# A change to a kernel

A Trainium2 kernel in raw Bass. Each change is traced through the code before it is run; then its result is given, and at the end why.

## The inputs

From the reference program:

~~~python
D_MODEL = 1024
BATCH = 1
SEQ = 256
DEPTH = 1
HEAD_DIM = 64
RMS_EPS = 1e-6
NEG_INF = -1e30
ATTN_SCALE = HEAD_DIM ** -0.5
POOL_WIDTH = 512
POOL_GROUPS = 4
POOL_GROUP_DIM = POOL_WIDTH // POOL_GROUPS
POOL_WINDOWS = (2, 4, 8, 16)
SWA_Q_HEADS = 8
SWA_KV_HEADS = 2
SWA_GROUP = SWA_Q_HEADS // SWA_KV_HEADS
SWA_WINDOW = 128
SWA_BLOCK = 128
SWA_WIDTH = SWA_Q_HEADS * HEAD_DIM
SWA_KV_WIDTH = SWA_KV_HEADS * HEAD_DIM
MOBA_HEADS = 8
MOBA_BLOCK = 256
MOBA_TOPK = 3
MOBA_Q_CHUNK = 64
MOBA_WIDTH = MOBA_HEADS * HEAD_DIM
N_BRANCH = 3
IN_SIZES = (POOL_WIDTH, POOL_WIDTH,
            SWA_WIDTH, SWA_KV_WIDTH, SWA_KV_WIDTH, SWA_WIDTH,
            MOBA_WIDTH, MOBA_WIDTH, MOBA_WIDTH, MOBA_WIDTH,
            N_BRANCH * D_MODEL)
IN_WIDTH = sum(IN_SIZES)
N_FOX_HEADS = 8
N_SB_HEADS = 8
FOX_WIDTH = N_FOX_HEADS * HEAD_DIM
SB_WIDTH = N_SB_HEADS * HEAD_DIM
N_GROUPS = 4
EXPERTS_PER_GROUP = 4
N_EXPERTS = N_GROUPS * EXPERTS_PER_GROUP
TOP_K_EXPERTS = 2
N_MOD = 6
def setup_inputs(seed=0):
    out = dict(first_inputs(seed))
    for name, value in second_inputs(seed + 1).items():
        if name != "x":
            out[name + "_2"] = value
    return out
def setup_inputs(seed=0):
    import zlib
    import numpy as np
    out = dict(_drawn_inputs(seed))
    spreads = {}
    factors = {'sink_logits': 8.0,
     'ada_b_2': 3.33,
     'norm1_g_2': 8.0,
     'b_forget_2': 8.0,
     'norm2_g_2': 5.529,
     'router_group_b_2': 8.0,
     'router_expert_b_2': 8.0,
     'final_g_2': 2.802}
    for name, (base, spread) in spreads.items():
        noise = np.random.default_rng([zlib.crc32(name.encode()), seed]).standard_normal(out[name].shape)
        drawn = base * np.exp(spread * noise) if base else spread * noise
        out[name] = jnp.asarray(drawn.astype(out[name].dtype))
    for name, factor in factors.items():
        out[name] = (out[name] * factor).astype(out[name].dtype)
    return out
~~~

## The kernel

This version passes the check below. Parts that the changes do not touch are left out, as marked.

~~~python
from contextlib import ExitStack
import numpy as np
import concourse.bass as bass
from concourse import mybir
F32 = mybir.dt.float32
F32R = mybir.dt.float32r
I32 = mybir.dt.int32
ALU = mybir.AluOpType
ACT = mybir.ActivationFunctionType
X = mybir.AxisListType.X
LN_EXP, SILU_SET = "natural_log_exp_and_others", "silu_and_others"
P = 128
T = 256
TT = T // P
D = 1024
KD = D // P
HD = 64
W512 = 512
EPS = 1e-6
NEG = -1e30
N_MOD = 6
N_EXPERTS = 16
# ... lines 23 to 25 left out
SLOTS = 64
PAIRS = N_EXPERTS // 2
WINDOWS = (2, 4, 8, 16)
CHUNK = KD * W512
RING = 5
DOUBLED = 4
SPLIT = 4
POOL_FROM = 4
FIRST = ("cv",)
# ... lines 35 to 41 left out
VEC = {}
# ... lines 43 to 48 left out
CON = {}
# ... lines 50 to 72 left out
def plan():
    steps = []
# ... lines 75 to 91 left out
    ada = list(range(2 * N_MOD))
# ... lines 93 to 114 left out
    for name in ("cz", "bz", "az", "ax", "cq", "ck"):
        unit("fm", name, 0)
        if name == "ck":
            unit("mix", 0)
        unit("fm", name, 1)
        if name in ("ax", "ck"):
# ... lines 121 to 127 stand in the diff
    low_due = None
    for n, (u, entering) in enumerate(seq):
        unit_and_heads(u, entering)
# ... lines 131 to 153 left out
    one, two, va, vb = ("wout", 1, 0), ("wout", 1, 1), ("va",), ("vb",)
    def merge_and_out(br, blk):
        first = blk == 1
# ... lines 157 to 220 left out
    for u, n in seq:
# ... lines 222 to 226 left out
        if u == ("tm", "h3", 0):
            steps.append(("y_split_low", "f"))
        if u == ("proj", "f", 0, 1):
            steps.append(("y_split", "s"))
# ... lines 231 to 237 stand in the diff
    steps.append(("scale_router",))
# ... lines 239 to 245 stand in the diff
    unit("logit", 0)
    steps.append(("residual", 0))
    unit("xT", 1, 1)
    unit("pick", 0)
    steps.append(("residual", 1))
    unit("logit", 1)
    steps.append(("scale", 3, 1))
# ... lines 253 to 261 stand in the diff
    split = []
    for s in [s for s in steps if s[0] != "split"]:
        split += [c for c in chunk_of(s) if c[0] != "ada" and c not in split]
    places, before = [], {}
# ... lines 266 to 276 left out
    for m, (place, first_use) in enumerate(places):
        if split[m] in PLACED:
            continue
        for i, q in enumerate(PIECES):
            at = min([place + i * (first_use - place) // (2 * SPLIT)] + [p for p, _ in places[m + 1:m + 2]])
# ... lines 282 to 285 left out
    steps = [x for i, s in enumerate(steps) for x in before.get(i, []) + [s]]
# ... lines 287 to 312 left out
STEPS, CHUNKS = plan()
UNITS = [s[1:] for s in STEPS if s[0] == "unit"]
SILU = ("cz", "bz", "az")
# ... lines 316 to 322 left out
def last_reader(chunk, first=False):
# ... lines 324 to 326 left out
    free, uses, slots, loads = [0] * RING, [0] * RING, [], []
# ... lines 328 to 333 left out
    return slots, loads, uses, sorted((at, s) for s, at in enumerate(free))
SLOTS_OF_CHUNKS, LOADS_OF_SLOT, DENSE_LOADS, SLOTS_LEFT = place_chunks()
# ... lines 336 to 342 left out
SILU_UNITS = [u for u in UNITS if u[0] == "fm" and u[1] in SILU]
SIGMOIDS = [s for s in STEPS if s[0] == "sigmoid"]
NORMS = [s[1:] for s in STEPS if s[0] == "norm"] + [(4, 0), (4, 1)]
HALF_NORMS = [s[1:] for s in STEPS if s[0] == "norm_half"]
XN_NORMS = [s for s in NORMS if s[0] in (0, 2, 3)]
def two_block_kernel(nc, a, out):
# ... lines 349 to 353 left out
    with ExitStack() as ctx:
        def sb(name, shape, dt=F32):
            return ctx.enter_context(nc.sbuf_tensor(name, shape, dt))
        def sem(name):
            return ctx.enter_context(nc.semaphore(name))
# ... lines 359 to 368 left out
        hT, work, mixed, gates, fa_w, fa_hi, x_res, sig, fox_pick = (two_names(n, shape) for n, shape in shared.items())
        as_rounded = lambda ap: bass.AP(rounded[ap.tensor.name], ap.offset, ap.ap)
        was_rounded = lambda ap: as_rounded(ap).bitcast(F32)
# ... lines 372 to 378 left out
        stat = sb("stat", [P, 10, 9])
        hstat = sb("hstat", [P, 2, 12])
        mod = sb("mod", [P, 2 * N_MOD, 4])
        aff = sb("aff", [P, 2, KD])
# ... lines 383 to 394 left out
        xn = gate_tm[:, 0]
        fin_g = sig[:, :, :].rearrange("p h n -> p (h n)")
        fox = sig[0:8, :, :].rearrange("p h n -> p (h n)").rearrange("p (r t) -> p r t", r=4)
        fox_split = sig[0:104, :, :].rearrange("p h n -> p (h n)")[:, 0:384]
        tmp = attn[:, :, :].rearrange("p b n -> p (b n)")[:, D:D + W512]
# ... lines 400 to 407 left out
        pool_x, pool_a, pool_b = (gates[:, n:n + 4, :] for n in (12, 16, 20))
        tm2 = lambda at: work[:, at:at + 1024].rearrange("p (t n) -> p t n", t=TT)
        qm, km, vm, qs = fm4(0), fm4(1024), tm2(2048), fm4(3072)
# ... lines 411 to 432 stand in the diff
            return unit_bank[n % 3] if n < n_late else bank[4 + (n - n_late) % 4]
        cs = lambda name: con[:, CON[name]]
        ident, ones = cs("ident"), cs("ones")
# ... lines 436 to 441 left out
        fin1_loaded = sem("fin1_loaded")
        fin2_loaded = sem("fin2_loaded")
# ... lines 444 to 470 left out
        xn_ready = sem("xn_ready")
        pooled_ready = sem("pooled_ready")
        scores_done = sem("scores_done")
        scores_masked = sem("scores_masked")
# ... lines 475 to 488 left out
        rstd_ready = sem("rstd_ready")
# ... lines 490 to 492 left out
        rounds_ready = sem("rounds_ready")
        dve_chain = sem("dve_chain")
        act_chain = sem("act_chain")
# ... lines 496 to 503 stand in the diff
        combine_ready = sem("combine_ready")
        actT_done = sem("actT_done")
        combT_done = sem("combT_done")
        actT_evicted = sem("actT_evicted")
        slotT_ready = sem("slotT_ready")
        y_high_ready = sem("y_high_ready")
        down_done = sem("down_done")
        gated_ready = sem("gated_ready")
        gated_left = sem("gated_left")
# ... lines 513 to 519 stand in the diff
        def evicted(u):
            return (act_evicted if evictor(u) == "act" else dve_evicted), evict_count(u)
# ... lines 522 to 568 left out
        def _(sp):
# ... lines 570 to 645 left out
            sp.wait_ge(unit_done, UNITS.index(("mix", 1)) + 1)
            load_early(EARLY_PARTS[1:])
            load(0, 0, 0, 1, True)
            sp.wait_ge(scores_masked, 32)
# ... lines 650 to 653 left out
            sp.wait_ge(rounds_ready, 1)
            rounds = sp.value_load(n_rounds[0:1, 0:1], min_val=1, max_val=T // SLOTS)
            with sp.If(rounds > 1):
                with sp.Fori(1, rounds) as r:
# ... lines 658 to 663 stand in the diff
                    sp.wait_ge(out_ready, 2 * t + half + 1)
                    sp.dma_start(out[0][t * P:(t + 1) * P, cols], x_res[:, t, cols]).then_inc(stored, 16)
            sp.wait_ge(stored, 16 * 2 * TT)
        @block.tensor
        def _(pe):
# ... lines 669 to 681 left out
            def wait_piece(n, c, q):
                if last_reader(c, first=True) == n + 1:
                    if low_on_dve(c, q):
                        pe.wait_ge(chunk_split, DVE_LOWS.index((c, q)) + 1)
                    else:
                        pe.wait_ge(chunk_split_pool, POOL_LOWS.index((c, q)) + 1)
# ... lines 688 to 884 left out
            def values(p):
                if p % 4 == 0:
                    pe.wait_ge(*evicted((("tm", "cv", 1), ("bkv",), ("tm", "va", 1), ("tm", "vb", 1))[p // 4]))
# ... lines 888 to 890 left out
                pair = [(h % 2, o_bank[HD * (h % 2):HD * (h % 2) + HD, :], operands(h)[2]) for h in (2 * p, 2 * p + 1)]
                for at, o, v in pair:
                    nc.tensor.matmul(o[:, 0:T], v[0], probT[:, at, 0:T], start=True, stop=False,
                                     skip_group_check=True)
                for at, o, v in pair:
                    last = nc.tensor.matmul(o[:, P:T], v[1], probT[:, at, T:T + P], start=False, stop=True,
                                            skip_group_check=True)
                last.then_inc(o_done, 1)
            def residual(n):
                t, half = n // 2, n % 2
                return nc.tensor.matmul(out_bank[n], ident, x_res[:, t, half * W512:(half + 1) * W512], start=True, stop=True,
                                        skip_group_check=True)
# ... lines 903 to 909 left out
            for s in STEPS:
                if s[0] == "residual":
                    if s[1] == 0:
# ... lines 913 to 921 stand in the diff
                elif s[0] == "unit":
                    unit(n, s[1:], (1,) if begun else (0, 1))
# ... lines 924 to 930 left out
            def scatter(odd, t, half):
                cols = slice(half * W512, (half + 1) * W512)
                for y in (y_high_pair, y_pair):
                    last = nc.tensor.matmul(out_bank[2 * t + half], as_rounded(slotT[odd][:, t * P:(t + 1) * P]),
                                            as_rounded(y[:, cols]), start=False, stop=True, skip_group_check=True)
# ... lines 936 to 963 stand in the diff
                def gate_up(e):
# ... lines 965 to 983 stand in the diff
                for t in range(TT):
                    for half in range(2):
                        last = scatter(1 - odd, t, half)
                last.then_inc(scatter_done, 1)
                pe.wait_ge(act_ready, it * 2 + 1)
                pe.wait_ge(act_ready, it * 2 + 2)
# ... lines 990 to 1000 stand in the diff
                            last = nc.tensor.matmul(gu_bank[e][HD * half:HD * half + HD, :],
                                                    actT[:, k, e * SLOTS:(e + 1) * SLOTS],
                                                    pair_rows(4 + e, odd, k)[:, half * W512:(half + 1) * W512],
                                                    start=k == 0, stop=k == 3, skip_group_check=True)
                    last.then_inc(down_done, 1)
# ... lines 1006 to 1009 left out
            pe.wait_ge(y_ready, rounds * (2 * PAIRS) + 1)
            for t in range(TT):
                scatter(1, t, 0)
            pe.wait_ge(y_ready, rounds * (2 * PAIRS) + 2)
# ... lines 1014 to 1016 left out
        def _(act_e):
            links = [0]
            def link(ins):
                links[0] += 1
                ins.then_inc(act_chain, 1)
                act_e.wait_ge(act_chain, links[0])
# ... lines 1023 to 1142 left out
            def sigmoid(first_tile):
# ... lines 1144 to 1152 left out
            def split(c, q):
# ... lines 1154 to 1158 left out
                if c == ROAMING:
                    if q == 0:
                        act_e.wait_ge(unit_done, last_reader(("proj", "b")))
                    elif q == 2:
                        act_e.wait_ge(*evicted(("proj", "a", 1, 1)))
                elif SPLITS.index(c) >= 2 and q == PIECES[0]:
                    act_e.wait_ge(unit_done, last_reader(SPLITS[SPLITS.index(c) - 2]))
                nc.scalar.activation(as_rounded(high_piece(c, q)), src[:, piece_of(c, q)], ACT.Copy).then_inc(chunk_hi, 1)
            def y_split(br):
                if br == "a":
# ... lines 1169 to 1185 stand in the diff
                nc.scalar.activation(as_rounded(fa_hi[:, :, :]), fa_w[:, :, :], ACT.Copy).then_inc(fa_hi_ready, 1)
            def logf():
                act_e.wait_ge(act_evicted, evict_count(("fa",)))
                link(nc.scalar.activation(fox[:, 1, :], fox[:, 0, :], ACT.Abs))
                link(nc.scalar.activation(fox[:, 2, :], fox[:, 1, :], ACT.Exp, scale=-1.0))
                nc.scalar.activation(fox[:, 1, :], fox[:, 2, :], ACT.Ln, bias=1.0).then_inc(fox_log, 1)
            n = 0
            for s in STEPS:
# ... lines 1194 to 1205 left out
                elif s[0] == "T":
                    turned(2 * s[1])
                    turned(2 * s[1] + 1)
                elif s[0] == "logf":
                    logf()
# ... lines 1211 to 1246 stand in the diff
        def _(pool_e):
            for s in STEPS:
                if s[0] == "split" and not low_on_dve(*s[1:]):
                    _, c, q = s
                    pool_e.wait_ge(chunk_hi, HIGHS.index((c, q)) + 1)
# ... lines 1252 to 1255 left out
        def _(dve):
            v = nc.vector
            links = [0]
            def link(ins):
                links[0] += 1
                ins.then_inc(dve_chain, 1)
                dve.wait_ge(dve_chain, links[0])
# ... lines 1263 to 1267 left out
            v.tensor_tensor(c_wide[:, :, 0], c_tmp[:, 0, :], vec[:, VEC["c"]], ALU.mult).then_inc(c_ready, 1)
            def picks():
# ... lines 1270 to 1274 left out
            def norm_half(n, t):
                s = stat[:, NORMS.index((n, t)), :]
                dve.wait_ge(half_sumsq_ready, HALF_NORMS.index((n, t)) + 1)
                v.tensor_scalar(s[:, 8:9], s[:, 6:7], 1.0 / D, EPS, ALU.mult, ALU.add).then_inc(half_mean_ready, 1)
# ... lines 1279 to 1281 left out
            def scale(n, t):
# ... lines 1283 to 1286 left out
                if (n, t) in HALF_NORMS:
                    dve.wait_ge(half_mean_ready, HALF_NORMS.index((n, t)) + 1)
                    eps = s[:, 8:9]
                v.tensor_scalar(s[:, 1:2], s[:, 0:1], 1.0 / D, eps, ALU.mult, ALU.add).then_inc(ms_ready, 1)
# ... lines 1291 to 1296 left out
                if n == 3:
                    last.then_inc(rstd_ready, 1)
                    return
                link(last)
                rstd = s[:, 7:8]
# ... lines 1302 to 1310 stand in the diff
                        dve.wait_ge(norm_rows_ready, 1)
                        v.scalar_tensor_tensor(xn[:, t, :], x_res[:, t, :], rstd, norm_rows, ALU.mult, ALU.mult)\
                         .then_inc(xn_ready, 1)
# ... lines 1314 to 1316 left out
                    v.tensor_scalar(xn[:, t, :], x_res[:, t, :], rstd, None, ALU.mult).then_inc(xn_ready, 1)
            def unit(n, u):
# ... lines 1319 to 1323 left out
                if kind == "fm":
# ... lines 1325 to 1327 left out
                    v.tensor_tensor(flat(z), b, sig[:, i % 2, :], ALU.mult).then_inc(dve_evicted, 1)
                    return
                dve.wait_ge(unit_done, n + 1)
                if u in HI_UNITS:
                    dve.wait_ge(hi_ready, HI_UNITS.index(u) + 1)
                if kind == "hT" and u[1] == 0:
                    _, _, t, half = u
                    rows, cols = slice(4 * half, 4 * half + 4), slice(t * P, (t + 1) * P)
# ... lines 1336 to 1371 left out
                elif kind == "proj":
# ... lines 1373 to 1377 left out
                    if br not in "cf":
                        link(last)
                        dst, one, two = dict(b="bbc", a="aab", s="ffs")[br]
# ... lines 1381 to 1394 left out
                elif kind == "logit":
                    dve.wait_ge(*evicted(("wout", 2, 1, 1)))
                    last = v.tensor_copy(logit_parts[u[1]], b[:, 0:P])
                elif kind == "pick":
# ... lines 1399 to 1401 left out
                    rstd = stat[:, NORMS.index((3, t)), 7:8]
                    dve.wait_ge(rstd_ready, t + 1)
                    dve.wait_ge(*evicted(("rbias",)))
# ... lines 1405 to 1416 stand in the diff
                dve.wait_ge(*evicted(("fm", "ax", 1)))
                src = pool_x
                for i, w in enumerate(WINDOWS):
# ... lines 1420 to 1431 left out
            def split_low(c, q):
                dve.wait_ge(chunk_hi, HIGHS.index((c, q)) + 1)
# ... lines 1434 to 1436 left out
            def y_split_low(br):
                dve.wait_ge(y_hi, Y_SPLITS.index(br) + 1)
                v.tensor_tensor(as_rounded(y_low[br]), y_low[br], was_rounded(y_high[br]), ALU.subtract).then_inc(y_split_done, 1)
# ... lines 1440 to 1442 left out
            def mods(i):
# ... lines 1444 to 1509 left out
            def logf():
# ... lines 1511 to 1523 left out
                v.tensor_copy(as_rounded(fox_split[HD + 32:HD + 40]), was_rounded(low_at)).then_inc(fox_split_done, 1)
            def ranks(dst, logits, n, scratch):
# ... lines 1526 to 1534 left out
                link(v.tensor_reduce(dst, more, X, ALU.add))
            def scale_router():
                dve.wait_ge(o_done, 16)
# ... lines 1538 to 1543 stand in the diff
                link(v.memset(slotT[1], 0.0))
                v.tensor_copy(as_rounded(slotT[1]), slotT[1]).then_inc(slotT_ready, 1)
            def route():
                dve.wait_ge(*evicted(("pick", 1)))
# ... lines 1548 to 1554 stand in the diff
                 .then_inc(group_shifted, 1)
                rank = rt[:, 150:190].rearrange("p (n e) -> p n e", e=4)
                ranks(rank, logits, fours, 400)
                erank = rank[:, TT:fours]
                top = rt[:, 200:208]
                two = rt[:, 210:242].rearrange("p (n e) -> p n e", e=4)
                v.tensor_scalar(top, rt[:, 150:158], 0.5, None, ALU.is_lt)
# ... lines 1562 to 1567 stand in the diff
                link(v.tensor_tensor(ed, ed, two, ALU.mult))
                link(v.tensor_reduce(esum, ed, X, ALU.add))
                v.reciprocal(gsum, gsum)
                link(v.reciprocal(f, esum))
# ... lines 1572 to 1597 stand in the diff
                    unit(n, s[1:])
# ... lines 1599 to 1618 stand in the diff
                for e in range(2):
# ... lines 1620 to 1645 stand in the diff
                    left = v.tensor_tensor(y_pair[rows, 0:W512], gu_bank[e][0:HD, :], gate_rows[0:HD, 1, 0:W512], ALU.mult)
                    if e == 1:
# ... lines 1648 to 1653 stand in the diff
                    v.tensor_tensor(as_rounded(y_pair[:, cols]), y_pair[:, cols], was_rounded(y_high_pair[:, cols]), ALU.subtract)\
                     .then_inc(y_ready, 1)
# ... lines 1656 to 1663 stand in the diff
                norm(4, t)
def by_partition(w):
    return np.ascontiguousarray(w.reshape(-1, P, w.shape[1]).transpose(1, 0, 2).reshape(P, -1))
def chunk_weights(inp, c):
    if c[0] == "ada":
        w, at = inp["ada_w_2"], c[1] * W512
# ... lines 1670 to 1673 left out
    elif c[0] == "wout":
        w, at = inp[("w_out", "w_out_2")[c[1] - 1]], c[2] * W512
# ... lines 1676 to 1680 left out
    elif c[0] in IN1 or c[0] in IN2:
        w, at = (inp["w_in"], IN1[c[0]]) if c[0] in IN1 else (inp["w_in_2"], IN2[c[0]])
    else:
        w, at = ((inp["w_in"], IN1["gate"]) if c[0][0] == "g" else (inp["w_in_2"], IN2["gate"]))
        at += W512 * int(c[0][1])
    return w[0][:, at:at + W512]
def kernel(**inputs):
# ... lines 1688 to 1690 left out
    columns = lambda v: v.reshape(-1, P).T
# ... lines 1692 to 1719 left out
~~~

## The check

Each version is built for the chip and then run in the instruction-level simulator with its race detector on. The run must end, and the outputs must be finite and agree with the reference within bounds. A version can fail by a data race, a semaphore race, a deadlock, NaN or inf, wrong values, a read of memory that it has not written, or a refusal by the build. The simulator fills memory that was never written with NaN and refuses most reads of bytes that still belong to an earlier tile. The race detector takes semaphore waits and drains, with what follows from them, as order. Queue order serves between TensorE's matmuls and transposes, except in the row-tile case below; on another engine it does not order a compute instruction's write after an earlier compute instruction's read, whatever the distance. It also counts as data races, when nothing orders them, two engines on one PSUM bank and 32-partition quadrant, reads included; two matmuls from different row tiles of one tiling mode into one bank and quadrant; and two Pool instructions in which different Q7 cores both read or both write the same 16 partitions, the cores being counted from each operand's start partition. A wait on an engine's compute instruction covers its earlier compute instructions. Most reads of SBUF or PSUM bytes last written under another tensor's name are refused, padding included.

## Change 1, to the kernel above

~~~diff
--- before.py
+++ after.py
@@ -121,7 +121,7 @@
             some_ada()
         if name == "ax":
             steps += [("picks",), ("pool",)]
-    steps.append(("load_final_g", 0))
+    steps.append(("load_final_g",))
     todo = pairs_of_heads(0)
     seq = [(("fm", "bq", 0), 1), (("fm", "bq", 1), 1), (("bkv",), 1)]
     seq += [(("tm", f"g{i}", t), 2 if (i, t) in ((2, 0), (3, 0), (0, 0)) else 1) for i in (4, 5, 2, 3, 0, 1) for t in range(TT)]
@@ -231,7 +231,7 @@
         if u == ("proj", "f", 1, 0):
             steps.append(("y_split_low", "s"))
     assert not todo
-    steps += [("sigmoid", 8), ("mods", 1), ("load_final_g", 1)]
+    steps += [("sigmoid", 8), ("mods", 1)]
     merge_and_out("s", 2)
     steps += [("norm", 3, 0), ("scale", 3, 0)]
     unit("rbias")
@@ -239,7 +239,7 @@
     unit("wout", 2, 1, 0)
     unit("xT", 0, 0)
     unit("xT", 0, 1)
-    steps += [("norm_half", 3, 1), ("xn", 3, 0), ("zero",)]
+    steps += [("norm_half", 3, 1), ("xn", 3, 0), ("zero",), ("xn_lo", 0)]
     unit("wout", 2, 1, 1)
     steps.append(("norm", 3, 1))
     unit("xT", 1, 0)
@@ -253,9 +253,9 @@
     unit("pick", 1)
     steps += [("xn", 3, 1), ("residual", 2)]
     some_ada()
-    steps.append(("route",))
+    steps += [("route",), ("xn_lo", 1)]
     unit("rank")
-    steps.append(("slots",))
+    steps += [("slots",), ("weigh",)]
     some_ada(mod_only=True)
     steps.append(("residual", 3))
     assert not ada and not ada_due
@@ -411,22 +411,26 @@
         kb2, vb2 = gates[:, 16:20, :], gates[:, 20:24, :].rearrange("p k t -> p (k t)").rearrange("p (t n) -> p t n", t=TT)
         kvs = work[:, 4096:4608]
         soft = mixed[:, 2, 0:3, :].rearrange("p k t -> p (k t)").rearrange("p (b n) -> p b n", b=2)
-        xg = work[:, 0:1024].rearrange("p (k s) -> p k s", k=KD)
-        onehot = work[:, 1024:1280].rearrange("p (t e s) -> p t e s", t=TT, e=2)
-        combine = work[:, 1280:1536].rearrange("p (t e s) -> p t e s", t=TT, e=2)
-        act = work[:, 1536:2048]
-        sil = work[:, 2048:3072].rearrange("p (e f) -> p e f", e=2)
-        actT = work[:, 3072:3584].rearrange("p (k s) -> p k s", k=4)
-        y_pair = work[:, 3584:4608]
+        xg = work[:, 0:2048].rearrange("p (k s) -> p k s", k=KD)
+        onehot = work[:, 2048:2560].rearrange("p (t e s) -> p t e s", t=TT, e=4)
+        act = work[:, 2560:3072]
+        sil = [work[HD:P, 3072:3584], tmp[HD:P, :]]
+        actT = work[:, 3584:4096].rearrange("p (k s) -> p k s", k=4)
+        y_pair = work[:, 4096:5120]
         y_high_pair = x_res[:, 1, :]
-        slotT = [work[:, at:at + T] for at in (4608, 5964)]
-        weight = work[:, 6220:6222]
-        rt = work[:, 4864:5964]
+        slotT = [work[:, at:at + T] for at in (5120, 6136)]
+        rt = work[:, 5376:6136]
+        combine = rt[:, 400:656].rearrange("p (t e s) -> p t e s", t=TT, e=2)
+        weight = work[:, 6392:6394]
+        xn_high = xn
+        xn_low = [fin_g, x_res[:, 0, :]]
+        fin2_g = gates[:, 8:12, :].rearrange("p k t -> p (k t)")
         psum = ctx.enter_context(nc.psum_tensor("psum", [P, 8, W512], F32))
         bank = [psum[:, i, :] for i in range(8)]
         unit_bank, o_bank, score_bank, trans_bank = bank[0:3], bank[3], bank[4:6], bank[6:8]
         out_bank = bank[0:4]
         gu_bank, x_bank = bank[4:6], bank[6:8]
+        FIRST_BANKS = (bank[4], bank[7], bank[5], bank[7])
         norm_rows = psum[:, 4:6, :].rearrange("p h n -> p (h n)")
         n_late = UNITS.index(("wout", 2, 1, 0))
         def unit_bank_of(n):
@@ -496,8 +500,7 @@
         onehot_ready = sem("onehot_ready")
         pos_moved = sem("pos_moved")
         gather_done = sem("gather_done")
-        xg_act = sem("xg_act")
-        xg_dve = sem("xg_dve")
+        xg_ready = [sem(f"xg_ready{q}") for q in range(4)]
         gu_done = sem("gu_done")
         silu_done = sem("silu_done")
         act_ready = sem("act_ready")
@@ -513,7 +516,8 @@
         y_ready = sem("y_ready")
         scatter_done = sem("scatter_done")
         tile_done = sem("tile_done")
-        residuals_done = sem("residuals_done")
+        residual_done = sem("residual_done")
+        xn_lo_ready = sem("xn_lo_ready")
         out_ready = sem("out_ready")
         stored = sem("stored")
         block = ctx.enter_context(nc.Block())
@@ -658,6 +662,8 @@
                     load_some(r * PAIRS, 0, 0, gates_0 + gates_1 + downs)
                     load_some(r * PAIRS + 1, 1, 1, gates_0 + gates_1)
                     load_rest_of_round(r)
+            sp.wait_ge(gu_done, rounds * (2 * PAIRS))
+            sp.dma_start(fin2_g, a["fin2"]).then_inc(fin2_loaded, 16)
             for t in range(TT):
                 for half in range(2):
                     cols = slice(half * W512, (half + 1) * W512)
@@ -913,9 +919,7 @@
                         for m in range(n_late - 3, n_late):
                             pe.wait_ge(*evicted(UNITS[m]))
                     pe.wait_ge(*evicted(("wout", 2, s[1] // 2, 1)))
-                    last = residual(s[1])
-                    if s[1] == 3:
-                        last.then_inc(residuals_done, 1)
+                    residual(s[1]).then_inc(residual_done, 1)
                 if s[0] == "begin":
                     unit(n, s[1:], (0,))
                     begun = True
@@ -936,28 +940,36 @@
                 return last
             def turn_slots(it):
                 pe.wait_ge(combine_ready, it + 1)
-                pe.wait_ge(xg_act, it + 1)
                 for t in range(TT):
                     last = nc.tensor.transpose(x_bank[0][:, t * P:(t + 1) * P],
                                                combine[:, t].rearrange("p e s -> p (e s)"), ident)
                 last.then_inc(combT_done, 1)
-            def gather(it, half, turned=None):
-                pe.wait_ge(onehot_ready, it + 1)
-                if half == 0 and turned is not None:
-                    pe.wait_ge(slotT_ready, turned + 2)
-                for k in range(4):
+            def gather_part(b, q, low):
+                for k in (2 * q, 2 * q + 1):
                     for t in range(TT):
-                        f = (4 * half + k) * P
-                        last = nc.tensor.matmul(x_bank[half][:, k * P:(k + 1) * P], xn[:, t, f:f + P],
-                                                onehot[:, t].rearrange("p e s -> p (e s)"),
-                                                start=t == 0, stop=t == TT - 1)
-                last.then_inc(gather_done, 1)
+                        x = xn_low[t] if low else xn_high[:, t, :]
+                        last = nc.tensor.matmul(b[:, k % 2 * T:(k % 2 + 1) * T], as_rounded(x[:, k * P:(k + 1) * P]),
+                                                as_rounded(onehot[:, t].rearrange("p e s -> p (e s)")),
+                                                start=not low and k == 2 * q and t == 0, stop=low and t == TT - 1,
+                                                skip_group_check=True)
+                return last
+            def gather(b, q):
+                gather_part(b, q, False)
+                gather_part(b, q, True).then_inc(gather_done, 1)
             pe.wait_ge(*evicted(("rank",)))
+            pe.wait_ge(*evicted(("ada", 2 * N_MOD - 1)))
+            pe.wait_ge(onehot_ready, 1)
             pe.wait_ge(xn_ready, len(XN_NORMS))
-            gather(0, 0)
-            gather(0, 1)
+            gather_part(FIRST_BANKS[0], 0, False)
+            gather_part(FIRST_BANKS[1], 1, False)
+            pe.wait_ge(xn_lo_ready, TT)
+            gather_part(FIRST_BANKS[0], 0, True).then_inc(gather_done, 1)
+            gather_part(FIRST_BANKS[1], 1, True).then_inc(gather_done, 1)
+            pe.wait_ge(*evicted(("mod", 2 * N_MOD - 1)))
+            gather(FIRST_BANKS[2], 2)
+            pe.wait_ge(xg_ready[1], 1)
+            gather(FIRST_BANKS[3], 3)
             turn_slots(0)
-            pe.wait_ge(*evicted(("mod", 2 * N_MOD - 1)))
             pe.wait_ge(rounds_ready, 1)
             rounds = pe.value_load(n_rounds[0:1, 0:1], min_val=1, max_val=T // SLOTS)
             def expert_pair(it, before, odd):
@@ -965,19 +977,18 @@
                     pair_loaded(pe, 2 * e, it, before, odd)
                     pair_loaded(pe, 2 * e + 1, it, before, odd)
                     for k in range(KD):
-                        if (e, k) == (0, 0):
-                            pe.wait_ge(xg_act, it + 1)
-                        if (e, k) == (0, 4):
-                            pe.wait_ge(xg_dve, it + 1)
+                        if e == 0 and k % 2 == 0:
+                            pe.wait_ge(xg_ready[k // 2], before + 1)
                         for half in range(2):
                             last = nc.tensor.matmul(gu_bank[e][HD * half:HD * half + HD, :],
-                                                    xg[:, k, e * SLOTS:(e + 1) * SLOTS],
+                                                    xg[:, k, (2 * odd + e) * SLOTS:(2 * odd + e + 1) * SLOTS],
                                                     pair_rows(2 * e + half, odd, k),
                                                     start=k == 0, stop=k == KD - 1, skip_group_check=True)
                     last.then_inc(gu_done, 1)
                 pe.wait_ge(gated_ready, it * 2 + 1)
                 gate_up(0)
-                gather(it + 1, 0, it)
+                pe.wait_ge(slotT_ready, it + 2)
+                turn_slots(it + 1)
                 pe.wait_ge(gated_ready, it * 2 + 2)
                 gate_up(1)
                 pe.wait_ge(y_ready, it * 2 + 2)
@@ -990,11 +1001,18 @@
                 for k in range(4):
                     last = nc.tensor.transpose(gu_bank[1][:, k * P:(k + 1) * P], act[:, k * P:(k + 1) * P], ident)
                 last.then_inc(actT_done, 1)
-                gather(it + 1, 1)
+                if odd:
+                    pe.wait_ge(onehot_ready, before + 2)
+                    gather(x_bank[1], 0)
+                    pe.wait_ge(slotT_ready, it + 3)
+                    gather(x_bank[0], 1)
                 pe.wait_ge(actT_evicted, it + 1)
                 for e in range(2):
-                    if e == 1:
-                        turn_slots(it + 1)
+                    if odd and e == 1:
+                        pe.wait_ge(xg_ready[0], before + 2)
+                        gather(x_bank[1], 2)
+                        pe.wait_ge(xg_ready[1], before + 2)
+                        gather(x_bank[0], 3)
                     pair_loaded(pe, 4 + e, it, before, odd)
                     for k in range(4):
                         for half in range(2):
@@ -1169,17 +1187,12 @@
                     act_e.wait_ge(*evicted(("mix", 1)))
                 act_e.wait_ge(o_evicted, dict(a=4, c=4, b=8, f=12, s=16)[br])
                 nc.scalar.activation(as_rounded(y_high[br]), y_low[br], ACT.Copy).then_inc(y_hi, 1)
-            def load_final_g(i):
-                if i == 0:
-                    act_e.wait_ge(*evicted(SILU_UNITS[-1]))
-                    act_e.dma_start(fin_g, a["fin1"]).then_inc(fin1_loaded, 16)
-                else:
-                    act_e.wait_ge(scores_done, 12)
-                    act_e.wait_ge(scores_masked, 24)
-                    act_e.dma_start(fin_g, a["fin2"]).then_inc(fin2_loaded, 16)
+            def load_final_g():
+                act_e.wait_ge(*evicted(SILU_UNITS[-1]))
+                act_e.dma_start(fin_g, a["fin1"]).then_inc(fin1_loaded, 16)
             def xn_scaled(n, t):
                 act_e.wait_ge(rstd_ready, t + 1)
-                nc.scalar.activation(xn[:, t, :], x_res[:, t, :], ACT.Identity,
+                nc.scalar.activation(as_rounded(xn_high[:, t, :]), x_res[:, t, :], ACT.Identity,
                                      scale=stat[:, NORMS.index((n, t)), 7:8]).then_inc(xn_ready, 1)
             def fa_split():
                 act_e.wait_ge(small_loaded, 16 * 3)
@@ -1211,36 +1224,41 @@
                 elif s[0] == "route":
                     act_e.wait_ge(group_shifted, 1)
                     nc.scalar.activation(rt[:, 100:140], rt[:, 100:140], ACT.Exp).then_inc(group_exp, 1)
-            def xg_half(it):
-                act_e.wait_ge(gather_done, it * 2 + 1)
-                for k in range(4):
-                    last = nc.scalar.activation(xg[:, k, :], x_bank[0][:, k * P:(k + 1) * P], ACT.Identity,
-                                                scale=aff[:, 1, k:k + 1],
-                                                bias=mod[:, 6:8, :].rearrange("p c j -> p (c j)")[:, k:k + 1])
-                last.then_inc(xg_act, 1)
-            xg_half(0)
+            def xg_phase(group, q, b):
+                act_e.wait_ge(gather_done, group * 4 + q + 1)
+                for k in (2 * q, 2 * q + 1):
+                    last = nc.scalar.activation(xg[:, k, :], b[:, k % 2 * T:(k % 2 + 1) * T], ACT.Identity,
+                                                scale=aff[:, 1, k:k + 1], bias=mod[:, 6 + k // 4, k % 4:k % 4 + 1])
+                last.then_inc(xg_ready[q], 1)
+            for q in range(3):
+                xg_phase(0, q, FIRST_BANKS[q])
             nc.scalar.preload_act_table_set(SILU_SET)
             act_e.wait_ge(rounds_ready, 1)
             rounds = act_e.value_load(n_rounds[0:1, 0:1], min_val=1, max_val=T // SLOTS)
             with act_e.Fori(0, rounds) as r:
-                with act_e.Fori(0, PAIRS) as pair:
-                    it = r * PAIRS + pair
-                    for e in range(2):
-                        act_e.wait_ge(gu_done, it * 2 + e + 1)
-                        nc.scalar.activation(sil[HD:P, e, :], gu_bank[e][0:HD, :], ACT.Silu).then_inc(silu_done, 1)
-                    act_e.wait_ge(actT_done, it + 1)
-                    nc.scalar.activation(actT.rearrange("p k s -> p (k s)"), gu_bank[1], ACT.Copy)\
-                      .then_inc(actT_evicted, 1)
-                    xg_half(it + 1)
-                    act_e.wait_ge(scatter_done, it + 1)
-                    for half in range(2):
-                        cols = slice(half * W512, (half + 1) * W512)
-                        if half == 0:
-                            act_e.wait_ge(gated_ready, it * 2 + 3)
-                            act_e.wait_ge(gated_left, it + 1)
-                        else:
-                            act_e.wait_ge(gated_ready, it * 2 + 4)
-                        nc.scalar.activation(as_rounded(y_high_pair[:, cols]), y_pair[:, cols], ACT.Copy).then_inc(y_high_ready, 1)
+                with act_e.Fori(0, PAIRS // 2) as two_pairs:
+                    for odd in range(2):
+                        it = r * PAIRS + two_pairs * 2 + odd
+                        group = r * (PAIRS // 2) + two_pairs + 1
+                        for e in range(2):
+                            act_e.wait_ge(gu_done, it * 2 + e + 1)
+                            nc.scalar.activation(sil[e], gu_bank[e][0:HD, :], ACT.Silu).then_inc(silu_done, 1)
+                        act_e.wait_ge(actT_done, it + 1)
+                        nc.scalar.activation(actT.rearrange("p k s -> p (k s)"), gu_bank[1], ACT.Copy)\
+                          .then_inc(actT_evicted, 1)
+                        if odd:
+                            xg_phase(group, 0, x_bank[1])
+                            xg_phase(group, 2, x_bank[1])
+                        act_e.wait_ge(scatter_done, it + 1)
+                        for half in range(2):
+                            cols = slice(half * W512, (half + 1) * W512)
+                            if half == 0:
+                                act_e.wait_ge(gated_ready, it * 2 + 3)
+                                act_e.wait_ge(gated_left, it + 1)
+                            else:
+                                act_e.wait_ge(gated_ready, it * 2 + 4)
+                            nc.scalar.activation(as_rounded(y_high_pair[:, cols]), y_pair[:, cols], ACT.Copy)\
+                              .then_inc(y_high_ready, 1)
             for t in range(TT):
                 norm(4, t)
         @block.gpsimd
@@ -1302,9 +1320,10 @@
                 if n in (1, 4):
                     dve.wait_ge(fin1_loaded if n == 1 else fin2_loaded, 16)
                     x = x_res[:, t, :] if n == 1 else psum[:, 2 * t:2 * t + 2, :].rearrange("p h n -> p (h n)")
+                    g = fin_g if n == 1 else fin2_g
                     for half in range(2):
                         cols = slice(half * W512, (half + 1) * W512)
-                        v.scalar_tensor_tensor(x_res[:, t, cols], x[:, cols], rstd, fin_g[:, cols], ALU.mult, ALU.mult)\
+                        v.scalar_tensor_tensor(x_res[:, t, cols], x[:, cols], rstd, g[:, cols], ALU.mult, ALU.mult)\
                          .then_inc(x1_ready if n == 1 else out_ready, 1)
                 else:
                     if n == 0:
@@ -1405,12 +1424,12 @@
                     v.scalar_tensor_tensor(rt[:, 32 + 4 * t:36 + 4 * t], b[:, 0:4], rstd, rbias[:, 0:4], ALU.mult, ALU.add)
                     last = v.scalar_tensor_tensor(rt[:, 40 + 16 * t:56 + 16 * t], b[:, 4:20], rstd, rbias[:, 4:20], ALU.mult, ALU.add)
                 elif kind == "rank":
-                    pos = rt[:, 300:336].rearrange("p (t e) -> p t e", t=TT)
+                    pos = rt[:, 300:340].rearrange("p (t e) -> p t e", t=TT)
                     sel = rt[:, 0:32].rearrange("p (t e) -> p t e", t=TT)
                     link(v.scalar_tensor_tensor(pos[:, :, 0:16], b[:, 0:32].rearrange("p (t e) -> p t e", t=TT), 1.0,
                                                 sel, ALU.add, ALU.mult))
                     link(v.tensor_scalar(pos[:, :, 0:16], pos[:, :, 0:16], -1.0, None, ALU.add))
-                    v.tensor_scalar(pos[:, :, 16:18], pos[:, :, 0:2], -float(SLOTS), None, ALU.add)
+                    v.tensor_scalar(pos[:, :, 16:20], pos[:, :, 0:4], -float(SLOTS), None, ALU.add)
                     last = v.tensor_reduce(rt[:, 340:341], b[:, 32:48], X, ALU.max)
                 last.then_inc(dve_evicted, 1)
             def pool():
@@ -1538,6 +1557,14 @@
                 link(v.memset(rt_wide, 0.0))
                 v.tensor_tensor(rt_wide[:, :, 0:20], rt_w[:, :, :], aff[:, 1, :].unsqueeze(2).to_broadcast([P, KD, 20]), ALU.mult)\
                  .then_inc(rt_scaled, 1)
+            def xn_lo(t):
+                i = NORMS.index((3, t))
+                dve.wait_ge(rstd_ready, t + 1)
+                dve.wait_ge(xn_ready, XN_NORMS.index((3, t)) + 1)
+                if t == 1:
+                    dve.wait_ge(residual_done, 2)
+                v.scalar_tensor_tensor(as_rounded(xn_low[t]), x_res[:, t, :], stat[:, i, 7:8], was_rounded(xn_high[:, t, :]),
+                                       ALU.mult, ALU.subtract).then_inc(xn_lo_ready, 1)
             def zero():
                 dve.wait_ge(o_done, 16)
                 v.memset(y_pair, 0.0).then_inc(gated_ready, 2)
@@ -1548,7 +1575,6 @@
                 fours = TT + TT * 4
                 logits = rt[:, 32:72].rearrange("p (n e) -> p n e", e=4)
                 shifted = rt[:, 100:140].rearrange("p (n e) -> p n e", e=4)
-                gd, ed = shifted[:, 0:TT], shifted[:, TT:fours]
                 most = rt[:, 80:90]
                 link(v.tensor_reduce(most, logits, X, ALU.max))
                 v.tensor_tensor(shifted, logits, most.unsqueeze(2).to_broadcast([P, fours, 4]), ALU.subtract)\
@@ -1562,6 +1588,12 @@
                 link(v.tensor_scalar(two, erank, 1.5, None, ALU.is_lt))
                 sel = rt[:, 0:32].rearrange("p (n e) -> p n e", e=4)
                 v.tensor_tensor(sel, two, top.unsqueeze(2).to_broadcast([P, 8, 4]), ALU.mult).then_inc(sel_ready, 1)
+            def weigh():
+                fours = TT + TT * 4
+                shifted = rt[:, 100:140].rearrange("p (n e) -> p n e", e=4)
+                gd, ed = shifted[:, 0:TT], shifted[:, TT:fours]
+                top = rt[:, 200:208]
+                two = rt[:, 210:242].rearrange("p (n e) -> p n e", e=4)
                 dve.wait_ge(group_exp, 1)
                 gsum, esum, f = rt[:, 250:252], rt[:, 254:262], rt[:, 264:272]
                 v.tensor_reduce(gsum, gd, X, ALU.add)
@@ -1572,26 +1604,26 @@
                 link(v.tensor_tensor(f, f, top, ALU.mult))
                 link(v.tensor_tensor(f.rearrange("p (t g) -> p t g", t=TT), f.rearrange("p (t g) -> p t g", t=TT),
                                      gsum.unsqueeze(2).to_broadcast([P, TT, 4]), ALU.mult))
-                comb = rt[:, 1000:1036].rearrange("p (t e) -> p t e", t=TT)
+                comb = rt[:, 720:760].rearrange("p (t e) -> p t e", t=TT)
                 for t in range(TT):
                     last = v.tensor_tensor(comb[:, t, 0:16].rearrange("p (g e) -> p g e", e=4), ed[:, 4 * t:4 * t + 4, :],
                                            f[:, 4 * t:4 * t + 4].unsqueeze(2).to_broadcast([P, 4, 4]), ALU.mult)
                 link(last)
-                link(v.tensor_copy(comb[:, :, 16:18], comb[:, :, 0:2]))
+                link(v.tensor_copy(comb[:, :, 16:20], comb[:, :, 0:4]))
             def slots():
                 dve.wait_ge(*evicted(("rank",)))
-                v.tensor_tensor(onehot, iota, columns(pos, 0), ALU.is_equal).then_inc(onehot_ready, 1)
+                v.tensor_tensor(as_rounded(onehot), iota, columns(pos, 0, 4), ALU.is_equal).then_inc(onehot_ready, 1)
                 r = rt[:, 344:348]
                 for i in range(3):
                     last = v.tensor_scalar(r[:, i:i + 1], rt[:, 340:341], SLOTS * (i + 1) + 0.5, None, ALU.is_gt)
                 link(last)
                 link(v.tensor_reduce(r[:, 3:4], r[:, 0:3], X, ALU.add))
                 v.tensor_scalar(n_rounds[:, :], r[:, 3:4], 1.0, None, ALU.add).then_inc(rounds_ready, 1)
-            pos = rt[:, 300:336].rearrange("p (t e) -> p t e", t=TT)
-            comb = rt[:, 1000:1036].rearrange("p (t e) -> p t e", t=TT)
-            iota = cs("iota").unsqueeze(1).unsqueeze(1).to_broadcast([P, TT, 2, SLOTS])
-            def columns(ap, pair):
-                return ap[:, :, bass.ds(pair * 2, 2)].unsqueeze(3).to_broadcast([P, TT, 2, SLOTS])
+            pos = rt[:, 300:340].rearrange("p (t e) -> p t e", t=TT)
+            comb = rt[:, 720:760].rearrange("p (t e) -> p t e", t=TT)
+            iota = cs("iota").unsqueeze(1).unsqueeze(1).to_broadcast([P, TT, 4, SLOTS])
+            def columns(ap, n, width):
+                return ap[:, :, bass.ds(n * width, width)].unsqueeze(3).to_broadcast([P, TT, width, SLOTS])
             n = 0
             for s in STEPS:
                 if s[0] == "unit":
@@ -1599,20 +1631,20 @@
                     n += 1
                 elif s[0] not in ("begin", "residual", "xn", "S", "split", "y_split", "sigmoid", "load_final_g"):
                     dict(norm_half=norm_half, split_low=split_low, y_split_low=y_split_low, fa_split=fa_split, norm=norm, P=probs, T=turned, V=outputs, pool=pool, mods=mods, logf=logf,
-                         zero=zero, scale_router=scale_router, picks=picks, scale=scale, route=route, slots=slots)[s[0]](*s[1:])
-            def xg_half(it):
-                dve.wait_ge(gather_done, it * 2 + 2)
-                for k in range(4, KD):
-                    last = v.tensor_scalar(xg[:, k, :], x_bank[1][:, (k - 4) * P:(k - 3) * P], aff[:, 1, k:k + 1],
-                                           mod[:, 7, k - 4:k - 3], ALU.mult, ALU.add)
-                last.then_inc(xg_dve, 1)
+                         zero=zero, scale_router=scale_router, picks=picks, scale=scale, route=route, slots=slots, weigh=weigh, xn_lo=xn_lo)[s[0]](*s[1:])
+            def xg_phase(group, q, b):
+                dve.wait_ge(gather_done, group * 4 + q + 1)
+                for k in (2 * q, 2 * q + 1):
+                    last = v.tensor_scalar(xg[:, k, :], b[:, k % 2 * T:(k % 2 + 1) * T], aff[:, 1, k:k + 1],
+                                           mod[:, 6 + k // 4, k % 4:k % 4 + 1], ALU.mult, ALU.add)
+                last.then_inc(xg_ready[q], 1)
             dve.wait_ge(rounds_ready, 1)
             rounds = dve.value_load(n_rounds[0:1, 0:1], min_val=1, max_val=T // SLOTS)
-            def combined(it, pair, first=False):
+            def combined(it, pair, odd, first=False):
                 if not first:
                     dve.wait_ge(combT_done, it)
-                dve.wait_ge(onehot_ready, it + 1)
-                v.tensor_tensor(combine, onehot, columns(comb, pair), ALU.mult).then_inc(combine_ready, 1)
+                v.tensor_tensor(combine, was_rounded(onehot[:, :, 2 * odd:2 * odd + 2, :]), columns(comb, pair, 2), ALU.mult)\
+                 .then_inc(combine_ready, 1)
             def slots_turned(it, odd):
                 dve.wait_ge(combT_done, it + 1)
                 turned = x_bank[0][:, 0:T]
@@ -1620,26 +1652,32 @@
                     v.tensor_reduce(weight[HD:P, e:e + 1], turned[e * SLOTS:(e + 1) * SLOTS, :], X, ALU.add)
                 v.tensor_scalar(as_rounded(slotT[odd]), turned, 0.0, None, ALU.not_equal).then_inc(slotT_ready, 1)
                 dve.wait_ge(slotT_ready, it + 2)
-            combined(0, 0, True)
-            xg_half(0)
+            dve.wait_ge(onehot_ready, 1)
+            combined(0, 0, 0, True)
             slots_turned(0, 0)
+            xg_phase(0, 3, FIRST_BANKS[3])
             dve.wait_ge(gated_ready, 2)
-            dve.wait_ge(residuals_done, 1)
+            dve.wait_ge(residual_done, 4)
             v.tensor_copy(as_rounded(y_high_pair), y_pair).then_inc(y_high_ready, 2)
             dve.wait_ge(y_high_ready, 2)
             v.tensor_tensor(as_rounded(y_pair), y_pair, was_rounded(y_high_pair), ALU.subtract).then_inc(y_ready, 2)
-            def expert_pair(it, pair, odd):
-                dve.wait_ge(gather_done, it * 2 + 2)
-                dve.wait_ge(combine_ready, it + 1)
-                v.tensor_tensor(onehot, iota, columns(pos, pair + 1), ALU.is_equal).then_inc(onehot_ready, 1)
-                combined(it + 1, pair + 1)
+            def expert_pair(it, group, two_pairs, odd):
+                pair = two_pairs * 2 + odd
+                if odd:
+                    dve.wait_ge(gather_done, group * 4 + 4)
+                    dve.wait_ge(combine_ready, it + 1)
+                    v.tensor_tensor(as_rounded(onehot), iota, columns(pos, two_pairs + 1, 4), ALU.is_equal).then_inc(onehot_ready, 1)
+                    dve.wait_ge(onehot_ready, group + 2)
+                combined(it + 1, pair + 1, 1 - odd)
                 for e in range(2):
                     dve.wait_ge(silu_done, it * 2 + e + 1)
-                    v.scalar_tensor_tensor(act[e * SLOTS:(e + 1) * SLOTS, :], sil[HD:P, e, :], weight[HD:P, e:e + 1],
+                    v.scalar_tensor_tensor(act[e * SLOTS:(e + 1) * SLOTS, :], sil[e], weight[HD:P, e:e + 1],
                                            gu_bank[e][HD:P, :], ALU.mult, ALU.mult).then_inc(act_ready, 1)
-                xg_half(it + 1)
+                dve.wait_ge(scatter_done, it + 1)
+                dve.wait_ge(act_ready, it * 2 + 2)
                 slots_turned(it + 1, 1 - odd)
-                dve.wait_ge(scatter_done, it + 1)
+                if odd:
+                    xg_phase(group + 1, 1, x_bank[0])
                 for e in range(2):
                     dve.wait_ge(down_done, it * 2 + e + 1)
                     rows = slice(e * SLOTS, (e + 1) * SLOTS)
@@ -1648,6 +1686,8 @@
                         left.then_inc(gated_left, 1)
                     v.tensor_tensor(y_pair[rows, W512:D], gu_bank[e][HD:P, :], gate_rows[HD:P, 1, W512:D], ALU.mult)\
                      .then_inc(gated_ready, 1)
+                    if odd and e == 0:
+                        xg_phase(group + 1, 3, x_bank[0])
                 for half in range(2):
                     cols = slice(half * W512, (half + 1) * W512)
                     dve.wait_ge(y_high_ready, it * 2 + half + 3)
@@ -1656,8 +1696,8 @@
             with dve.Fori(0, rounds) as r:
                 with dve.Fori(0, PAIRS // 2) as two_pairs:
                     for odd in range(2):
-                        expert_pair(r * PAIRS + two_pairs * 2 + odd, two_pairs * 2 + odd, odd)
-                dve.wait_ge(onehot_ready, r * PAIRS + PAIRS + 1)
+                        expert_pair(r * PAIRS + two_pairs * 2 + odd, r * (PAIRS // 2) + two_pairs, two_pairs, odd)
+                dve.wait_ge(onehot_ready, r * (PAIRS // 2) + PAIRS // 2 + 1)
                 v.tensor_scalar(pos, pos, -float(SLOTS), None, ALU.add).then_inc(pos_moved, 1)
                 dve.wait_ge(pos_moved, r + 1)
             for t in range(TT):
~~~

### Trace

1. The hunks in order.
- Plan: one `load_final_g` step. New steps are `("xn_lo", 0)`, `("xn_lo", 1)` and `("weigh",)`.
- Layout of `work`: xg 0:2048, onehot 2048:2560, act 2560:3072, sil[0] 3072:3584, actT 3584:4096, y_pair 4096:5120, slotT at 5120 and 6136, rt 5376:6136, weight 6392:6394. combine is in rt, sil[1] in `tmp`, xn_low in `sig` and `x_res[:, 0]`, and fin2_g in gates 8:12. FIRST_BANKS is 4, 7, 5, 7.
- Semaphores: xg_ready[4], residual_done and xn_lo_ready replace three others.
- SP: loads fin2 after gu_done.
- PE: residual increments; gathers run per group of four experts, in quarters, high plus low.
- ACT: the second final_g load goes, xn is written rounded, and there are xg phases and pair loops by two.
- DVE: pos and comb have 20 columns, weigh is split off, combine takes half of onehot, and slot turning moves.

2. Layout. The `work` ranges touch without overlap: 5120+256=5376, 5376+760=6136, 6136+256=6392. The highest index rises from 6222 to 6394; the width of `work` is in left-out lines. Within rt, pos is 300:340 and the maximum is 340:341, so 2×20 columns fit. comb at 720:760 ends at rt's end. combine at 400:656 lies on the scratch of `ranks(..., 400)`, whose last instruction is linked, so that use is over. The scratch's extent is left out. The memset of y_pair now covers 4608:5120; it waits `o_done` 16, and other tenants there are not printed.

3. Rounded names. `as_rounded(xn_high...)` needs the tensor behind `gate_tm` to have a second name. Its definition is left out; gates has at least 24 blocks of 256, which fits 3×2×1024. onehot is written rounded twice (`slots`, `expert_pair`), read rounded by PE and through `was_rounded` in `combined`. xn_high is read in `xn_lo` through `was_rounded`. combine is plain on both sides. No printed read uses a wrong name.

4. Does `xn_lo(0)` overwrite live `sig`? It follows `zero`, which waits `o_done` 16, so the fox scores on PE have finished. The removed ACT load with its waits on scores_done and scores_masked had no other printed user.

5. `xn_lo(1)` writes x_res[:, 0]. Its readers include residuals 0 and 1, closed by `dve.wait_ge(residual_done, 2)`, ACT's scaling of tile 0, closed by the xn_ready wait, and DVE's own `xn_lo(0)`, closed by the rstd_ready wait. It reads x_res[:, 1], which DVE later writes as y_high_pair. DVE queue order does not cover that write after read. The chain is xn_lo_ready, then PE's `wait_ge(xn_lo_ready, TT)`, gather_done 4, and DVE's `xg_phase(0, 3, ...)` before the copy. It is ordered. residual_done 4 covers the last residuals.

6. First banks. Late units use `bank[4 + (n - n_late) % 4]`. The printed order is wout, xT, xT, wout, xT, logit, xT, pick, logit, pick, giving banks 4,5,6,7,4,5,6,7,4,5. If the left-out `some_ada` emits mod 10 then ada 11, these take 6 and 7, rank takes 4 and the last mod takes 5. PE waits for rank and ada 11 before banks 4 and 7, and for mod 11 before bank 5, which agrees. The second use of bank 7 waits `xg_ready[1]` 1.

7. Accumulation. In `gather_part`, start holds only for the first high matmul of a quarter. The Trainium skill's PSUM page says first_mm clears the bits of the whole bank on the quadrants written, and a later matmul overwrites where a bit is clear and adds where it is set. So k=2q+1, t=0 overwrites its 256 columns, and t=1 and the two low parts add. In the opening, the low part of bank 4 follows the start in bank 7, which is another zero region. The sums are sound.

8. First counts. gather_done goes 1,2,3,4 over banks 4,7,5,7. ACT reads q 0,1,2; DVE reads q 3. DVE does `combined(0, 0, 0, True)` before waiting combT_done 1. PE's `turn_slots(0)` needs combine_ready 1 and comes after xg_ready[1] from ACT. No cycle.

9. it=0, even. `before` comes from left-out lines; the group count is taken, as for `pair_loaded`. gate_up(0) passes every xg_ready at 1, which also frees bank 5 from ACT's q2 read. Turning pair 1 needs slotT_ready 2 (memset plus first turning) and combine_ready 2. DVE makes that from onehot columns 2:4 after combT_done 1. Before overwriting weight and slotT[1], DVE waits scatter_done 1 and act_ready 2, closing both hazards.

10. it=1, odd. DVE waits gather_done 4 and combine_ready 2, writes onehot for group 1, waits onehot_ready 2, then makes combine from columns 0:2. PE turns it, scatters, transposes act, and gathers q0 into bank 7 (gather_done 5). It waits slotT_ready 4, met when DVE has run `slots_turned(2, 0)` (initially 1, turning j gives j+2), so 4 matches it+3. Then q1 goes into bank 6 (6).

11. Could the second half of it=1 lock? PE needs actT_evicted 2, which ACT gives before its xg phases. The e=0 down matmul gives down_done 3. PE then waits xg_ready[0] 2 from ACT, gathers q2 (7), waits xg_ready[1] 2 from DVE, which ran phase 1 before waiting down_done, and gathers q3 (8). DVE's phase 3 sits after its e=0 product and waits 8. Every producer comes before its consumer.

12. Banks in the loop. Bank 6 is next turned into after gate_up has passed xg_ready[3], so DVE's read is over. Bank 7 is next written after xg_ready[2]. xg is overwritten only after gathers that follow both gate_ups on PE. xg_ready[1] changes producer from ACT to DVE, ordered through PE's wait for 1 and later gathers.

13. Middle and last trips. For it=7 with rounds 1, group=3: `columns(pos, 4, 4)` takes 16:20, written as 0:4 less SLOTS, and comb pair 8 takes 16:18, copied. In a second round it=8 uses group 4 and xg_ready 5. The trailing gathers have consumers on ACT and DVE.

14. sil[1] in `tmp` is written after gu_done, which follows act_ready of the previous pair, so the old DVE read is done. ACT's k 4 and 5 now use mod[:, 7] and aff, written on DVE long before onehot_ready, which precedes gather_done.

15. fin2_g is loaded after `gu_done` reaches 16·rounds, the true total. xn_high would be gates 0:8, disjoint from 8:12. Whether down weights lie in 8:12 is in left-out lines. The product waits fin2_loaded.

16. `weigh` follows `slots`. group_exp is waited for, top and two are covered by links in route, and the comb copy is linked before `combined`. slots no longer needs the exponentials.

17. Forecast. No printed line yields a certain fault. The unseen risks are the width of `work`, the tenants of gates 8:12, and the bank numbers. The riskiest new access is the write of y_high_pair over x_res[:, 1] after `xn_lo(1)` read it, closed by DVE's wait for gather_done in `xg_phase(0, 3, ...)`. A pass is expected.

Verdict before the run: it passes the check (chance of passing: 75 in 100).

### Result

The version passed the check.

## Why change 1 passed

A near version failed with a data race:

~~~text
RaceCondition: Single-core race (core 0)
WRITE(work) without proper synchronization with prior op READ(work) which is DVE instruction #594, but this WRITE is only synchronized with DVE instructions through #593.
[cut]
~~~

From that version to this one:

~~~diff
--- before.py
+++ after.py
@@ -951,5 +951,6 @@
                         last = nc.tensor.matmul(b[:, k % 2 * T:(k % 2 + 1) * T], as_rounded(x[:, k * P:(k + 1) * P]),
                                                 as_rounded(onehot[:, t].rearrange("p e s -> p (e s)")),
-                                                start=not low and t == 0, stop=low and t == TT - 1, skip_group_check=True)
+                                                start=not low and k == 2 * q and t == 0, stop=low and t == TT - 1,
+                                                skip_group_check=True)
                 return last
             def gather(b, q):
@@ -1643,5 +1644,5 @@
                 if not first:
                     dve.wait_ge(combT_done, it)
-                v.tensor_tensor(combine, was_rounded(onehot)[:, :, 2 * odd:2 * odd + 2, :], columns(comb, pair, 2), ALU.mult)\
+                v.tensor_tensor(combine, was_rounded(onehot[:, :, 2 * odd:2 * odd + 2, :]), columns(comb, pair, 2), ALU.mult)\
                  .then_inc(combine_ready, 1)
             def slots_turned(it, odd):
@@ -1674,4 +1675,5 @@
                                            gu_bank[e][HD:P, :], ALU.mult, ALU.mult).then_inc(act_ready, 1)
                 dve.wait_ge(scatter_done, it + 1)
+                dve.wait_ge(act_ready, it * 2 + 2)
                 slots_turned(it + 1, 1 - odd)
                 if odd:
~~~

The easiest break is the moved `slots_turned(it + 1, 1 - odd)`. Its `v.tensor_reduce(weight[HD:P, e:e + 1], ...)` overwrites `weight`, which lies in `work`, while the `act` products read `weight[HD:P, e:e + 1]` as their scalar.

`dve.wait_ge(scatter_done, it + 1)` does not cover those reads, because PE increments `scatter_done` before it waits on `act_ready`. The deciding rule comes from the check: DVE queue order does not order a write after an earlier read. `dve.wait_ge(act_ready, it * 2 + 2)` supplies the order.

The near version lacks that wait. The message gives READ(work) as DVE #594, with order only through #593. Likely #593 is the `combine` product, which `combT_done` covers through PE's wait on `combine_ready`, and #594 is the first `act` product. The message does not name the writing instruction.

The kernel before the change was protected by `xg_half(it + 1)`. It waited for a gather that PE issued after both `act_ready` waits, and it stood before `slots_turned`.

The near version also set start at every k with t = 0. By the PSUM page, the second start clears the bits of the first k's columns, so the low part would overwrite the high sum; not run to a value. The passing version starts only at `k == 2 * q`.

On a chip. No chip run of this version is shown, and a pass in the simulator leaves that open.

The trace in hindsight. The forecast was right. Step 9 decided it: "DVE waits scatter_done 1 and act_ready 2, closing both hazards" separates the scatter's read of `slotT[1]` from the products' read of `weight`. Step 7 closed the start-flag risk. Step 17 ranked the `y_high_pair` write as riskiest, while the near run broke at the access closed in step 9.

The recount agrees: slotT_ready 4 at it=1, onehot_ready 5 after round one, the last columns 16:20.

Steps 2, 3, 6, 9 and 15 leaned on left-out lines: the width of `work`, the tensor behind `gate_tm`, the `some_ada` order, `before` as group count, and tenants of gates 8:12. The pass settles these for the simulator's input; whether a second round ran is not shown.

To carry over. When a DVE step that overwrites a small scalar buffer is moved ahead of a wait, check that a remaining wait still covers the last DVE instruction reading that buffer. A semaphore that PE raises before it waits for those readers does not.
